# A change to a kernel

A Trainium2 kernel in Tile. Each change is traced through the code before it is run; then its result is given, and at the end why.

## The inputs

From the reference program:

~~~python
D_MODEL = 1024
BATCH = 1
SEQ = 256
DEPTH = 2
CHUNK = 64
EPS = 1e-6
ROPE_BASE = 10000.0
RET_HEADS = 4
RET_DIM = 128
RET_VDIM = 128
ATT_HEADS = 8
ATT_DIM = 64
ATT_LEFT_CHUNKS = 8
REL_CLIP = 128
REL_SIZE = CHUNK - 1 + REL_CLIP + 1
SB_HEADS = 16
SB_DIM = 64
SB_BLOCK = 128
N_EXPERTS = 16
N_GROUPS = 4
TOP_K = 2
D_EXPERT = 512
N_EVEN = (DEPTH + 1) // 2
N_ODD = DEPTH // 2
RET_W = RET_HEADS * RET_DIM
RET_VW = RET_HEADS * RET_VDIM
ATT_W = ATT_HEADS * ATT_DIM
EVEN_IN = 2 * RET_W + 2 * RET_VW + 3 * ATT_W
EVEN_MIX = RET_VW + ATT_W
EVEN_SPLITS = (RET_W, 2 * RET_W, 2 * RET_W + RET_VW, 2 * RET_W + 2 * RET_VW,
               2 * RET_W + 2 * RET_VW + ATT_W, 2 * RET_W + 2 * RET_VW + 2 * ATT_W)
SB_W = SB_HEADS * SB_DIM
ODD_IN = 3 * SB_W
HEAD_DIM = 64
ROPE_DIM = HEAD_DIM // 4
ROPE_THETA = 500000.0
Q_BLOCK = 128
FOX_HEADS = D_MODEL // (2 * HEAD_DIM)
NSA_HEADS = D_MODEL // (2 * HEAD_DIM)
NSA_KV_GROUPS = 2
NSA_HPG = NSA_HEADS // NSA_KV_GROUPS
def setup_inputs(seed=0):
    out = dict(first_inputs(seed))
    for name, value in second_inputs(seed + 1).items():
        if name != "x":
            out[name + "_2"] = value
    return out
def setup_inputs(seed=0):
    import zlib
    import numpy as np
    out = dict(_drawn_inputs(seed))
    spreads = {}
    factors = {'att_q_norm_g': 8.0,
     'att_k_norm_g': 3.837,
     'ev_cmp_pos_k_2': 29.431,
     'ev_cmp_pos_v_2': 4.089,
     'od_lambda_2': 8.0,
     'od_subln_g_2': 64.0,
     'att_rel_bias': 3.241}
    for name, (base, spread) in spreads.items():
        noise = np.random.default_rng([zlib.crc32(name.encode()), seed]).standard_normal(out[name].shape)
        drawn = base * np.exp(spread * noise) if base else spread * noise
        out[name] = __import__('jax').numpy.asarray(drawn.astype(out[name].dtype))
    for name, factor in factors.items():
        out[name] = (out[name] * factor).astype(out[name].dtype)
    return out
~~~

## The kernel

This version passes the check below. Parts that the changes do not touch are left out, as marked.

~~~python
import math
from collections import deque
from contextlib import ExitStack, contextmanager
import numpy as np
import concourse.bass as bass
import concourse.tile as tile
from concourse import mybir
from concourse._compat import with_exitstack
F32 = mybir.dt.float32
F32R = mybir.dt.float32r
BF16 = mybir.dt.bfloat16
I32 = mybir.dt.int32
# ... lines 13 to 17 left out
P = 128
D = 1024
S = 256
# ... lines 21 to 29 left out
FIRST = 2
# ... lines 31 to 56 left out
def shape_constants():
# ... lines 58 to 63 left out
    keep, ko = _pack([
# ... lines 65 to 67 left out
        ("before", np.tile(np.concatenate([np.arange(4)[None, :] > np.arange(4)[:, None],
                                           np.arange(4)[None, :] < np.arange(4)[:, None]], axis=1).reshape(1, 32), (P, 1))),
# ... lines 70 to 72 left out
        ("slots", np.tile(np.arange(1, 257), (P, 1))),
# ... lines 74 to 87 left out
    t = np.arange(S)
# ... lines 89 to 106 left out
    return {"keep": keep, "masks": masks, "sums": sums, "first": first, "hot": np.ascontiguousarray(hot)}, ko, fo
class Net:
    def __init__(self, ctx, tc, I, C, ko, fo):
        self.tc, self.nc, self.I, self.C = tc, tc.nc, I, C
# ... lines 111 to 114 left out
        self.ring = en(tc.tile_pool(name="ring", bufs=RING))
        self.hl = en(tc.tile_pool(name="hl", bufs=HL))
        self.sp = en(tc.tile_pool(name="sp", bufs=2))
# ... lines 118 to 124 left out
        self.stream, self.split_units, self.raws, self.live, self.hold = deque(), deque(), {}, 0, False
# ... lines 126 to 132 left out
    def phase(self, name, ring=0, shared=False):
# ... lines 134 to 150 left out
    def bank(self, shape, name="bk", dt=F32):
# ... lines 152 to 156 left out
        elif len(shape) == 4:
# ... lines 158 to 197 left out
    def plan_rows(self, W, ks=None):
# ... lines 199 to 208 left out
    def plan_out(self, W, order=None):
# ... lines 210 to 235 left out
        I = self.I
# ... lines 237 to 419 left out
    def hT_tiles(self):
        return (self.htp.tile([P, KD, S], F32R, tag="hThi", name="hThi"),
                self.htp.tile([P, KD, S], F32R, tag="hTlo", name="hTlo"))
# ... lines 423 to 431 left out
    def norm_cols(self, ps, hT, t, k0, A=None, B=None, both=False):
# ... lines 433 to 440 left out
        if B is None:
            f = self.sp.tile([P, 4, P], F32, tag="e1", name="hTf")
# ... lines 443 to 454 left out
        f = self.sp.tile([P, 4, P], F32, tag="e1", name="hTf")
# ... lines 456 to 503 left out
    def spread(self, ap, rs, scale=1.0):
        ps = self.bank([P, S], name="rsb")
# ... lines 506 to 508 left out
        R = ap.tile([P, S], F32, name="rsb")
# ... lines 510 to 533 left out
    def start(self):
        nc, I = self.nc, self.I
        self.kt = self.gp.tile([P, self.C["keep"].shape[1]], F32, name="kt")
# ... lines 537 to 552 left out
        cc = self.sp.tile([8, P], F32, tag="gt", name="cc")
        o, r, n = self.ko["inv2"]
        self.dma(cc, I["c"].rearrange("o (k p) -> (o k) p", p=P))
        self.dma(self.kt[:, 0:o + n], self.C["keep"][:, 0:o + n])
# ... lines 557 to 559 left out
    def biases(self):
        I = self.I
        v = self.sp.tile([P, P], F32, tag="e2", name="v1")
# ... lines 563 to 570 left out
    def vectors(self, ap):
        nc, I = self.nc, self.I
# ... lines 573 to 576 left out
        self.dma(self.kt[:, o:], self.C["keep"][:, o:])
# ... lines 578 to 598 left out
        mk = self.sp.tile([P, 4 * P], F32, tag="e2", name="mk")
# ... lines 600 to 621 left out
    def ada(self, n, aside=False):
        nc, I = self.nc, self.I
        for l, w, half in [self.ada_todo.popleft() for _ in range(n)]:
# ... lines 625 to 628 left out
            if aside:
                row = self.sp.tile([P, 512], F32, tag="gt", name="adarow")
            else:
                ps = self.bank([P, 512], name="ada")
            for r in range(2):
                raw = self.ada_raw.popleft() if self.ada_raw else self.ada_part(l, w, half, r)
                for j in range(4):
# ... lines 636 to 639 left out
                    elif r + j == 0:
# ... lines 641 to 644 left out
            if not aside:
                row = self.sp.tile([P, 512], F32, tag="gt", name="adarow")
# ... lines 647 to 676 left out
    def out_start(self, oT, W, ks, parts, order=None):
# ... lines 678 to 720 left out
    def add_gated(self, gate):
        nc = self.nc
        def done(t, ps):
            for c in range(2):
                tmp = self.sp.tile([P, 512], F32, tag="gt" if t else "e2", name="gt2")
# ... lines 726 to 730 left out
    def post_norm(self, ps, t, gbc, rs=None, out=None):
# ... lines 732 to 738 left out
        for c in range(2):
            tmp.append(self.sp.tile([P, 512], F32, tag="e2", name="gt2"))
# ... lines 741 to 782 left out
    def p_T(self, ap, p, bufs=2):
# ... lines 784 to 812 left out
    def rel_setup(self, ap):
        nc, I = self.nc, self.I
# ... lines 815 to 822 left out
        rbT = self.sp.tile([96, 2, 8], F32, tag="gt", name="rbT")
# ... lines 824 to 827 left out
        ext = self.sp.tile([8, 384], F32, tag="gt", name="rbE")
# ... lines 829 to 831 left out
    def mixer0(self):
        nc, I = self.nc, self.I
        W = I["even_w_in"][0]
        fo = self.fo
        with self.phase("m0") as ap:
            oT = ap.tile([P, KD, S], F32R, name="oTh"), ap.tile([P, KD, S], F32R, name="oTl")
# ... lines 838 to 874 left out
            def rotated(dst):
                def evac(t, ps):
                    v = ps.rearrange("p (h two d) -> p h two d", h=4, two=2)
                    t1 = self.sp.tile([P, 4, 2, 64], F32, tag="e1", name="e1")
                    t2 = self.sp.tile([P, 4, 2, 64], F32, tag="e2", name="e2")
# ... lines 880 to 893 left out
            def normed(i, g, scale):
                def evac(t, ps):
                    sq = self.sp.tile([P, 512], F32, tag="e1", name="e1")
# ... lines 897 to 902 left out
                    qn = self.sp.tile([P, 8, 64], F32, tag="e2", name="e2")
                    nc.vector.tensor_tensor(qn, ps.rearrange("p (h d) -> p h d", h=8),
                                            r.unsqueeze(2).to_broadcast([P, 8, 64]), op=ALU.mult)
                    if not att:
                        att["qk"] = self.sp.tile([P, 2, 4, S], F32, tag="xn", name="aqk", bufs=1)
# ... lines 908 to 969 left out
            for t in range(2):
                sq = self.sp.tile([P, 512], F32, tag="e1", name="e1")
# ... lines 972 to 975 left out
                g = self.sp.tile([P, 4, 128], F32, tag="e2", name="e2")
# ... lines 977 to 1003 left out
            def out(h):
# ... lines 1005 to 1007 left out
                o = self.bank([P, S], name="ao")
# ... lines 1009 to 1017 left out
    def router(self, l):
# ... lines 1019 to 1021 left out
        rwa = self.sp.tile([P, KD, NE], F32, tag="gt", name="rwa")
        self.rwp = self.sp.tile([P, KD, 2, NE], F32R, tag="e1", name="rwp")
# ... lines 1024 to 1027 left out
        rwb = self.sp.tile([P, KD, NE], F32, tag="gt", name="rwb")
# ... lines 1029 to 1033 left out
    def moe(self, l):
        nc, I, tc = self.nc, self.I, self.tc
# ... lines 1036 to 1038 left out
        with self.phase(f"moe{l}", MOE_RING, True) as mp:
# ... lines 1040 to 1046 left out
            kept = self.sp.tile([P, 4, 256], F32R, tag="gate", name="kept")
# ... lines 1048 to 1054 left out
            def logits(t):
# ... lines 1056 to 1060 left out
                lg[t] = self.sp.tile([2 * NE, P], F32, tag="gt", name="lg")
# ... lines 1062 to 1079 left out
            for t in range(2):
                scored(t)
            self.warm(WARM[2])
            nc.scalar.activation(sc, sc, AF.Sigmoid)
            parts(1)
            sel = mp.tile([P, 2, 16], F32, name="sel")
            V.tensor_tensor(sel, sc, rbias.unsqueeze(1).to_broadcast([P, 2, 16]), op=ALU.add)
            def rank(val, n, nm):
                c = self.sp.tile([P, n, 4, 8], F32, tag="gt", name=nm + "c")
                own = val.unsqueeze(3).to_broadcast([P, n, 4, 4])
                other = val.unsqueeze(2).to_broadcast([P, n, 4, 4])
                V.tensor_tensor(c[:, :, :, 0:4], other, own, op=ALU.is_gt)
                V.tensor_tensor(c[:, :, :, 4:8], other, own, op=ALU.is_ge)
                m = self.k("before").rearrange("p (a b) -> p a b", a=4).unsqueeze(1).to_broadcast([P, n, 4, 8])
                V.tensor_tensor(c, c, m, op=ALU.mult)
                r = mp.tile([P, n, 4], F32, name=nm + "r")
                V.tensor_reduce(r, c, axis=AX.X, op=ALU.add)
                return r
            sel4 = sel.rearrange("p t (g e) -> p (t g) e", e=4)
            pair = mp.tile([P, 8, 6], F32, name="pair")
            V.tensor_tensor(pair[:, :, 0:3], sel4[:, :, 0:3], sel4[:, :, 1:4], op=ALU.add)
            V.tensor_tensor(pair[:, :, 3:5], sel4[:, :, 0:2], sel4[:, :, 2:4], op=ALU.add)
            V.tensor_tensor(pair[:, :, 5:6], sel4[:, :, 0:1], sel4[:, :, 3:4], op=ALU.add)
            gs = mp.tile([P, 2, 4], F32, name="gs")
            V.tensor_reduce(gs.rearrange("p t g -> p (t g)"), pair, axis=AX.X, op=ALU.max)
            re = rank(sel4, 8, "e")
            rg = rank(gs, 2, "g")
            V.tensor_scalar(re, re, 1.5, None, op0=ALU.is_lt)
            pick = mp.tile([P, 2, 16], BF16, name="pick")
            V.scalar_tensor_tensor(pick.rearrange("p t (g e) -> p (t g) e", e=4),
                                   rg.rearrange("p t g -> p (t g)").unsqueeze(2).to_broadcast([P, 8, 4]), 0.5, re,
                                   op0=ALU.is_lt, op1=ALU.mult)
            pr = self.bank([P, 2, 16], name="pr")
            ones = self.b16["ones"]
            mm(pr[:, 0, :], self.b16["lexc"], pick[:, 0, :], start=True, stop=True)
            mm(pr[:, 1, :], ones, pick[:, 0, :], start=True, stop=False)
            mm(pr[:, 1, :], self.b16["lexc"], pick[:, 1, :], start=False, stop=True)
            rk = mp.tile([P, 2, 16], F32, name="rk")
            V.scalar_tensor_tensor(rk, pr, 1.0, pick, op0=ALU.add, op1=ALU.mult)
            pc = self.bank([1, 16], name="pc")
            mm(pc, ones[:, 0:1], pick[:, 0, :], start=True, stop=False)
            mm(pc, ones[:, 0:1], pick[:, 1, :], start=False, stop=True)
            self.warm(WARM[3])
            cnt = mp.tile([1, 8], F32, name="cnt")
            V.tensor_reduce(cnt, pc.rearrange("p (a b) -> p a b", b=2), axis=AX.X, op=ALU.max)
            for p in range(FIRST):
                V.tensor_tensor(cnt[:, 7:8], cnt[:, p:p + 1], cnt[:, 7:8], op=ALU.max)
            cnti = mp.tile([1, 8], I32, name="cnti")
            V.tensor_copy(cnti, cnt)
            cs = mp.tile([P, 2, 16], F32, name="cs")
            V.tensor_tensor(cs, sc, pick, op=ALU.mult)
            den = mp.tile([P, 2], F32, name="den")
            V.tensor_reduce(den, cs, axis=AX.X, op=ALU.add)
            V.reciprocal(den, den)
            V.tensor_tensor(cs, cs, den.unsqueeze(2).to_broadcast([P, 2, 16]), op=ALU.mult)
            ch = mp.tile([P, 2, 16], F32R, name="ch")
            cl = mp.tile([P, 2, 16], F32R, name="cl")
            self.split(cs, ch, cl)
            def hot(ps, c0, n):
                m, ohs = 2 * len(ps), []
                io = slots[:, c0:c0 + n].unsqueeze(1).to_broadcast([P, m, n])
                for t in range(2):
                    if m == 4:
                        oh = kept[:, t, :].rearrange("p (e s) -> p e s", e=m)
                    else:
                        oh = mp.tile([P, m, n], F32R, tag=f"oh{m}{t}", name="oh")
                    e = rk[:, t, 2 * ps[0]:2 * ps[0] + m].unsqueeze(2).to_broadcast([P, m, n])
                    V.tensor_tensor(oh, e, io, op=ALU.is_equal)
                    ohs.append(oh.rearrange("p e s -> p (e s)"))
                return ohs
            def gather(oh, hg, k0=0, k1=KD):
                n = hg.shape[2]
                per = min(512 // n, 4)
                for b0 in range(k0, k1, per):
                    ph = self.bank([P, per, n], name="ph")
                    for b in range(per):
                        for i, (t, xx) in enumerate(((0, xh), (0, xl), (1, xh), (1, xl))):
                            pin(mm(ph[:, b, :], xx[:, t, 128 * (b0 + b):128 * (b0 + b) + 128], oh[t],
                                   start=i == 0, stop=i == 3))
                    for b in range(per):
# ... lines 1160 to 1177 stand in the diff
                for i in range(P // m):
                    e = 2 * p + i % 2
                    nc.scalar.copy(ws[m * i:m * i + m, :], pw[m * i:m * i + m, e:e + 1])
                return Sm, ws
            def up(p, W):
                new = p % 2 == 0
                if new:
                    hg = self.sp.tile([P, KD, 256], F32, tag="xn", name="hg", bufs=1)
                    self.first = hot((p, p + 1), 0, 64), hg
                    gather(*self.first, 0, 4)
                oh, hg = self.first
                q = slice(128 * (p % 2), 128 * (p % 2) + 128)
                pg = self.bank([P, 512], name="pg")
                pu = self.bank([P, 512], name="pu")
                for w, pp in ((W[0], pg), (W[1], pu)):
                    for k in range(KD):
                        if new and w is W[0] and k == 4:
                            gather(oh, hg, 4, 8)
                        for j in range(2):
                            pin(mm(pp[64 * j:64 * j + 64, :], hg[:, k, q][:, 64 * j:64 * j + 64], w[j][k // 4][:, k % 4, :],
                                   start=k == 0, stop=k == KD - 1, tile_position=(0, 64 * j)))
                if self.pending:
                    self.pending()
                Sm, ws = places([oh[t][:, q] for t in range(2)], p, 0)
                hd = self.sp.tile([P, 512], F32, tag="e1", name="hd")
                nc.scalar.activation(hd, pg, AF.Silu)
                V.tensor_tensor(hd, hd, pu, op=ALU.mult)
                pt = self.bank([P, 4, P], name="hT")
                for k in range(4):
                    self.tr(pt[:, k, :], hd[:, 128 * k:128 * k + 128])
                hidT = self.sp.tile([P, 4, P], F32, tag="e2", name="hidT")
                V.tensor_copy(hidT, pt)
                return hidT, Sm, ws
            def scatter(py, t, c, Sm, eh, el):
                mm(py, Sm, eh, start=True, stop=False)
                mm(py, Sm, el, start=False, stop=True)
                xs = self.x[:, t, 512 * c:512 * c + 512]
                V.tensor_tensor(xs, xs, py, op=ALU.add)
            def down(W, hidT, Sm, ws, last=False):
                eo = self.htp.tile([P, 4, 512], F32R, tag="hThi", name="eo")
                po = [self.bank([P, 512], name="po") for c in range(2)]
                for k0 in (0, 2):
                    for c in range(2):
                        for k in range(k0, k0 + 2):
                            for j in range(2):
                                pin(mm(po[c][64 * j:64 * j + 64, :], hidT[:, k, 64 * j:64 * j + 64],
                                       W[2][j][k // 2][:, k % 2, 512 * c:512 * c + 512], start=k == 0, stop=k == 3,
                                       tile_position=(0, 64 * j)))
                eh, el = [eo[:, c, :] for c in range(2)], [eo[:, 2 + c, :] for c in range(2)]
                order = [(c, t) for c in range(2) for t in range(2)]
                def back(n=4):
                    for c, t in [order.pop(0) for i in range(n)]:
                        scatter(self.bank([P, 512], name="py"), t, c, Sm[:, 128 * t:128 * t + 128], eh[c], el[c])
                for c in range(2):
                    cs = slice(512 * c, 512 * c + 512)
                    of = self.sp.tile([P, 512], F32, tag="gt", name="of")
                    V.scalar_tensor_tensor(of, po[c], ws, gate[:, cs], op0=ALU.mult, op1=ALU.mult)
                    if last and c:
                        back(1)
                    nc.scalar.copy(eh[c], of)
                    lo = V.tensor_tensor(el[c], of, eh[c].bitcast(F32), op=ALU.subtract)
                    if last:
                        pin(lo)
                    if last and c == 0:
                        self.table("natural_log_exp_and_others")
                self.pending = back
                if last:
# ... lines 1245 to 1251 stand in the diff
                pp = self.bank([P, 512], name="pgu")
                for gu in ((0, 1),) if W else ((0,), (1,)):
                    w = W[:2] if W else [weights(src, 512, p, self.spare) if c in gu else None
                                         for c, src in enumerate(("exp_w_gate", "exp_w_up"))]
                    for k in range(KD):
                        for c in gu:
                            for j in range(2):
                                i = 2 * c + j
                                mm(pp[32 * i:32 * i + 32, :], hg[:, k, 32 * j:32 * j + 32], w[c][j][k // 4][:, k % 4, :],
                                   start=k == 0, stop=k == KD - 1, tile_position=(0, 32 * i))
# ... lines 1262 to 1268 stand in the diff
                for k in range(4):
                    self.tr(pt[:, k, :], hd[:, 128 * k:128 * k + 128])
# ... lines 1271 to 1277 stand in the diff
                    for i in range(4):
                        j, c = i % 2, i // 2
                        mm(po[32 * i:32 * i + 32, :], hidT[:, k, 32 * j:32 * j + 32],
                           w[j][k // 2][:, k % 2, 512 * c:512 * c + 512], start=k == 0, stop=k == 3,
                           tile_position=(0, 32 * i))
                of = self.sp.tile([P, 512], F32, tag="gt", name="of")
                for c in range(2):
                    h = slice(64 * c, 64 * c + 64)
                    V.scalar_tensor_tensor(of[h, :], po[h, :], ws[h, :], gate[h, 512 * c:512 * c + 512], op0=ALU.mult,
                                           op1=ALU.mult)
                if own:
                    eh, el = (self.sp.tile([P, 512], F32R, tag="e1", name="eoa") for i in range(2))
                else:
                    eo = self.htp.tile([P, 4, 512], F32R, tag="hThi", name="eo")
                    eh, el = eo[:, 0, :], eo[:, 1, :]
                self.split(of, eh, el)
                for c in range(2):
                    h = slice(64 * c, 64 * c + 64)
                    for t in range(2):
                        scatter(self.bank([P, 512], name="py"), t, c, Sm[h, 128 * t:128 * t + 128], eh[h, :], el[h, :])
            def rounds(p, r, W):
                if r < 7:
                    with tc.If(count > 32 + 32 * r):
                        if p == 7 and r == 1:
# ... lines 1302 to 1309 stand in the diff
                w = I[src][l, 2 * p], I[src][l, 2 * p + 1]
                n = w[0].shape[1]
                into = [t.rearrange("p (k n) -> p k n", n=n) for t in into or [self.slot([P, 2048]) for i in range(4)]]
                cut = [(j, k0) for k0 in range(0, w[0].shape[0], step) for j in range(2)]
                t = [self.fetch(raw, w[j][k0:k0 + step, :]) for raw, (j, k0) in zip(into, cut)]
# ... lines 1315 to 1335 stand in the diff
                    down(W, *own, True)
    def mixer1(self):
        nc, I = self.nc, self.I
        W = I["odd_w_in"][0]
        V, Sc = nc.vector, nc.scalar
        mm = nc.tensor.matmul
        with self.phase("m1", 1) as ap:
            oT = ap.tile([P, KD, S], F32R, name="oTh"), ap.tile([P, KD, S], F32R, name="oTl")
            hT = self.norm_T(self.x, *self.scale_shift(1, 0))
            part = {}
            nuinc = ap.tile([P, P], F32R, name="nuinc")
            nones = ap.tile([P, P], F32R, name="nones")
            def dense(g):
                qkv = self.room()[:, 0:1536].rearrange("p (i b s) -> p i b s", i=3, b=2)
                part[g] = qT, kT, v = [qkv[:, i] for i in range(3)]
                yield from self.lin_rows(hT, W[:, 2048 + 256 * g:2304 + 256 * g], lambda t, ps: self.copy(v[:, t, :], ps))
                yield from self.lin_cols(hT, W[:, 256 * g:256 * g + 256],
                                         lambda b, ps: Sc.activation(qT[:, b, :], ps, AF.Copy, scale=0.125))
                yield from self.lin_cols(hT, W[:, 1024 + 256 * g:1280 + 256 * g], lambda b, ps: self.copy(kT[:, b, :], ps))
            st = {}
            us = self.sp.tile([P, 5, 384], F32, tag="xn", name="us", bufs=1)
            def scores(i):
                if i % 4 == 0:
                    self.drain()
                    if i < 12:
                        self.todo.append(dense(i // 4 + 1))
                    else:
                        self.todo.append(self.out_start(oT, I["odd_w_out"][0], 6, [(0, 0), (0, 1), (1, 0)]))
                b, m = 64 * (i % 2), i % 4 // 2
                qT, kT, _ = part[i // 4]
                q, k = qT[b:b + 64, m, :], kT[b:b + 64, m, :]
                z = self.bank([P, 384], name="z")
                mm(z[:, 0:256], k[:, 0:128], q, start=True, stop=False)
                mm(z[:, 256:384], k[:, 128:256], q[:, 128:256], start=False, stop=False)
                self.add_mask(z, "stick")
                u = us[:, i % 5, :]
                V.tensor_scalar(u, z, 60.0, None, op0=ALU.min)
                Sc.activation(u, u, AF.Exp)
                Sc.activation(u, u, AF.Ln, bias=1.0)
                V.tensor_tensor(u, u, z, op=ALU.max)
                uh = ap.tile([P, 384], F32R, tag="uh", name="uh", bufs=2)
                ul = ap.tile([P, 384], F32R, tag="ul", name="ul", bufs=2)
                self.split(u, uh, ul)
                st[i] = z, uh, ul
            def sums(i):
                z, *uu = st[i]
                for u in uu:
                    mm(z[:, 0:256], nuinc, u[:, 0:256], start=False, stop=False, skip_group_check=True)
                    mm(z[:, 128:256], nones, u[:, 256:384], start=False, stop=False, skip_group_check=True)
                    mm(z[:, 256:384], nuinc, u[:, 256:384], start=False, stop=u is uu[1], skip_group_check=True)
                a = ap.tile([P, 384], F32, tag="a", name="a", bufs=2)
                Sc.activation(a, z, AF.Exp)
                st[i] = a
            def out(i):
                b, a = 64 * (i % 2), st[i]
                if i % 2 == 0:
                    st["o"] = self.bank([P, 256], name="so")
                o, v = st["o"], part[i // 4][2]
                vs = slice(64 * (i % 4), 64 * (i % 4) + 64)
                mm(o[b:b + 64, :], v[:, 0, vs], a[:, 0:256], start=True, stop=False, tile_position=(0, b))
                mm(o[b:b + 64, 128:256], v[:, 1, vs], a[:, 256:384], start=False, stop=True, tile_position=(0, b))
                if i % 2:
                    Sc.copy(oT[0][:, i // 2, :], o)
                    V.tensor_tensor(oT[1][:, i // 2, :], o, oT[0][:, i // 2, :].bitcast(F32), op=ALU.subtract)
                    self.ready = i // 2 + 1
            pin = self.tc.keep_in_program_order
            first = self.sp.tile([P, 2, P], F32, tag="e2", name="sums")
            pin(nc.gpsimd.dma_start(first, self.C["sums"][:, P:].rearrange("p (i q) -> p i q", i=2)))
            self.run(dense(0))
            self.flush()
            self.along(self.ada(8, True), ADA1)
            pin(V.tensor_copy(nones, first[:, 0, :]))
            pin(V.tensor_copy(nuinc, first[:, 1, :]))
            self.pipe(16, (scores, sums, out), 1.1)
            self.drain()
            self.settle()
            self.router(1)
            self.out_end(self.add_gated(self.gate[1, 2]), False)
    def rope_setup(self):
        nc = self.nc
# ... lines 1416 to 1447 left out
    def rope_rows(self, view, t, nh):
# ... lines 1449 to 1451 left out
        a = self.sp.tile([P, 4, nh, 8], F32, tag="e2", name="rope")
# ... lines 1453 to 1458 left out
    def mixer2(self):
        nc, I = self.nc, self.I
        V, Sc, G = nc.vector, nc.scalar, nc.gpsimd
        mm = nc.tensor.matmul
        W = I["ev_w_in_2"][0]
        with self.phase("m2") as ap:
# ... lines 1465 to 1473 left out
            nqT = ap.tile([P, 4, S], F32, name="nqT")
            kT2 = ap.tile([P, 2, S], F32, name="kT2")
# ... lines 1476 to 1479 left out
            fall = ap.tile([72, S], F32R, name="fall")
# ... lines 1481 to 1491 left out
            def dense(g):
                c0 = 256 * g
                if not fx:
                    fx["qk"] = self.sp.tile([P, 2, 4, S], F32, tag="xn", name="fqk", bufs=1)
# ... lines 1496 to 1510 left out
            def prepared(t):
# ... lines 1512 to 1515 left out
                qs = self.sp.tile([P, 4, 2, 64], F32, tag="gt", name="qs")
# ... lines 1517 to 1531 left out
            def forget():
# ... lines 1533 to 1542 left out
                pg = self.bank([72, S], name="fall")
# ... lines 1544 to 1549 left out
            def compressed():
# ... lines 1551 to 1557 left out
                pp = self.bank([P, 2, 16], name="posT")
                for i in range(2):
                    self.tr(pp[:, i, :], pos[:, i, :])
                V.tensor_copy(posT, pp)
                for i, (nm, c0) in enumerate((("k", 520), ("v", 648))):
# ... lines 1563 to 1568 left out
                    Y[nm] = self.sp.tile([P, 16, 2, 16], F32, tag="e1", name="Y")
# ... lines 1570 to 1581 left out
                for nm in "kv":
# ... lines 1583 to 1588 left out
                    part.append(self.sp.tile([P, P], F32, tag="e2", name="cpart"))
# ... lines 1590 to 1611 left out
                rep = self.sp.tile([P, 2, 4, 16], F32, tag="e2", name="rep")
# ... lines 1613 to 1639 left out
                pt = self.bank([P, S], name="csT")
# ... lines 1641 to 1655 left out
            def nout(i):
# ... lines 1657 to 1659 left out
                if br == 0:
                    cz["o"] = self.bank([P, S], name="no")
# ... lines 1662 to 1682 left out
            def out(h):
                if h % 2 == 0:
                    return
                o = self.bank([P, S], name="fo")
# ... lines 1687 to 1696 left out
            oT = ap.tile([P, KD, S], F32R, name="oTh"), ap.tile([P, KD, S], F32R, name="oTl")
# ... lines 1698 to 1705 left out
    def mixer3(self):
        nc, I = self.nc, self.I
        V, Sc, G = nc.vector, nc.scalar, nc.gpsimd
        mm = nc.tensor.matmul
        W = I["od_w_in_2"][0]
        lam_init = 0.8 - 0.6 * math.exp(-0.3 * 1)
        with self.phase("m3") as ap:
# ... lines 1713 to 1729 left out
            def dense(g):
                qT = ap.tile([P, 2, S], F32, tag="qT", name="qT", bufs=2)
                kT = ap.tile([P, 2, S], F32, tag="kT", name="kT", bufs=2)
                v = ap.tile([P, 2, 256], F32, tag="v", name="v", bufs=2)
                part[g] = qT, kT, v
                def rotated(dst, sc):
                    def evac(t, ps):
                        rows = self.sp.tile([P, 256], F32, tag="e1", name="e1")
# ... lines 1738 to 1774 left out
            def out(h):
# ... lines 1776 to 1785 left out
                def turn():
                    ps = self.bank([P, S], name="trr")
# ... lines 1788 to 1796 left out
            oT = ap.tile([P, KD, S], F32R, name="oTh"), ap.tile([P, KD, S], F32R, name="oTl")
# ... lines 1798 to 1819 left out
    def cross(self, l):
        nc, I = self.nc, self.I
        V, Sc = nc.vector, nc.scalar
        mm = nc.tensor.matmul
        with self.phase(f"ca{l}") as ap:
            kT, v = self.kv[:, 0], self.kv[:, 1]
            qT = ap.tile([P, 2, S], F32, name="qT")
            keys = self.memory_keys(l)
            hT, fs = self.norm_raw(ap, self.sand(l, 2),
                               (ap.tile([P, KD, S], F32R, name="hTh"), ap.tile([P, KD, S], F32R, name="hTl")),
                                   lambda t, hT: (next(keys), next(keys)))
            self.run(keys)
            oT = ap.tile([P, 2, S], F32R, name="oTh"), ap.tile([P, 2, S], F32R, name="oTl")
# ... lines 1833 to 1871 left out
            for t in range(2):
                oo = self.sp.tile([P, 512], F32, tag="e1", name="e1")
# ... lines 1874 to 1881 left out
    def ffn(self, l, out=None):
        nc, I = self.nc, self.I
        V, Sc = nc.vector, nc.scalar
        mm = nc.tensor.matmul
        with self.phase(f"ff{l}", 2) as ap:
# ... lines 1887 to 1907 left out
            fh = ap.tile([P, 2, S], F32R, name="fh")
            fl = ap.tile([P, 2, S], F32R, name="fl")
# ... lines 1910 to 1921 left out
            def up(f):
                pp = self.bank([P, 2, 256], name="pgu")
                for i, W in enumerate((wg, wu)):
                    wh, wl = self.unit(W)
                    for k in range(KD):
                        self.mm3(pp[:, i, :], (wh[:, k, :], wl[:, k, :]), (hi[:, k, :], lo[:, k, :]), k == 0, k == KD - 1)
                    self.free()
                g = ap.tile([P, 256], F32, tag="g", name="g", bufs=3)
                if not rsb:
                    rsb.append(self.spread(ap, rs))
                V.tensor_tensor(g, pp[:, 0, :], rsb[0], op=ALU.mult)
                Sc.activation(g, g, AF.Silu)
                V.tensor_tensor(g, g, pp[:, 1, :], op=ALU.mult)
                gh = ap.tile([P, 256], F32R, tag="gh", name="gh", bufs=6)
                gl = ap.tile([P, 256], F32R, tag="gl", name="gl", bufs=6)
                self.split(g, gh, gl)
                act[f] = gh, gl
            def down(f, t, cc=(0, 1)):
                if t == 0:
                    act[f] += self.unit(wd)
                gh, gl, wh, wl = act[f]
                ts = slice(128 * t, 128 * t + 128)
                for c in cc:
                    cs = slice(512 * c, 512 * c + 512)
                    self.mm3(y[t][c], (gh[:, ts], gl[:, ts]), (wh[:, 0, cs], wl[:, 0, cs]), f == 0, f == nf - 1,
                             f >= late)
                if t and 1 in cc:
                    self.free()
            late = nf - 4
            for f in range(2, nf + 1):
                if f == 2:
                    turned(0)
                if f < nf:
                    up(f)
                if f == 2:
                    turned(1)
                if f == nf:
                    down(late, 1)
                for d in ((0, 1) if f == 2 else (f - 1,)):
                    down(d, 0)
                    if d < late:
                        down(d, 1)
            self.post_norm(y[0], 0, gbc, (rs, rsd), out)
            self.hold = True
            for c in range(2):
                for f in range(late + 1, nf):
                    down(f, 1, (c,))
            self.post_norm(y[1], 1, gbc, (rs, rsd), out)
@with_exitstack
def tile_net(ctx, tc, I, C, ko, fo, out, stages=None):
    nc = tc.nc
    net = Net(ctx, tc, I, C, ko, fo)
    on = lambda s: stages is None or s in stages
# ... lines 1975 to 1992 left out
    with net.shared("x1"):
        if on("mix1"):
            net.mixer1()
        elif on("moe1"):
# ... lines 1997 to 2025 left out
    arrays, I = {}, {}
# ... lines 2027 to 2029 left out
        I[name] = nc.dram_tensor(f"in_{name}", a.shape, mybir.dt.from_np(a.dtype), kind="ExternalInput").ap()
# ... lines 2031 to 2040 left out
~~~

## The check

Each version is built for the chip and then run in the instruction-level simulator with its race detector on. The run must end, and the outputs must be finite and agree with the reference within bounds. A version can fail by a data race, a semaphore race, a deadlock, NaN or inf, wrong values, a read of memory that it has not written, or a refusal by the build. The simulator fills memory that was never written with NaN and refuses most reads of bytes that still belong to an earlier tile. Tile gives a tile its slot at its first write; tiles of one tag take their slots in the order in which the code first writes them, while other ready work may be reordered; a deadlock over slots is found when the kernel is built.

## Change 1, to the kernel above

~~~diff
--- before.py
+++ after.py
@@ -1160,18 +1160,18 @@
                         k = b0 + b
                         nc.scalar.activation(hg[:, k, :], ph[:, b, :], AF.Identity,
                                              scale=A[:, k:k + 1], bias=B[:, k:k + 1])
-            def places(oh, p, r, keep=True):
+            def places(oh, p, r):
                 pS = self.bank([P, 256], name="pS")
                 pw = self.bank([P, 16], name="pw")
                 for t in range(2):
                     self.tr(pS[:, 128 * t:128 * t + 128], oh[t].bitcast(F32))
                     mm(pw, oh[t], ch[:, t, :], start=t == 0, stop=False)
                     mm(pw, oh[t], cl[:, t, :], start=False, stop=t == 1)
-                if keep:
-                    Sm = kept[:, 3 if r else 2, :]
+                if not r:
+                    Sm = kept[:, 2, :]
                     ws = mp.tile([P, 1], F32, tag="ws", name="ws", bufs=3)
                 else:
-                    Sm = self.sp.tile([P, 256], F32R, tag="e1", name="Sma")
+                    Sm = self.sp.tile([P, 256], F32R, tag="e2", name="Sma")
                     ws = mp.tile([P, 1], F32, tag="wsa", name="wsa")
                 nc.scalar.copy(Sm, pS)
                 m = 32 if r else 64
@@ -1245,7 +1245,7 @@
                     back(3)
                     if l:
                         self.split_ahead(PRE)
-            def more_up(p, r, W, hidT, keep):
+            def more_up(p, r, W, hidT):
                 oh = hot((p,), 32 + 32 * r, 32)
                 hg = self.sp.tile([P, KD, 64], F32, tag="e1", name="hga")
                 gather(oh, hg)
@@ -1262,7 +1262,7 @@
                 twice = self.sp.tile([P, 2, 2, 64], F32R, tag="gt", name="ohd")
                 for t in range(2):
                     V.tensor_copy(twice[:, t], oh[t].unsqueeze(1).to_broadcast([P, 2, 64]))
-                Sm, ws = places([twice[:, t].rearrange("p c s -> p (c s)") for t in range(2)], p, r, keep)
+                Sm, ws = places([twice[:, t].rearrange("p c s -> p (c s)") for t in range(2)], p, r)
                 hd = self.sp.tile([P, 512], F32, tag="gt", name="hda")
                 nc.scalar.copy(hd, pp)
                 pt = self.bank([P, 4, P], name="hT")
@@ -1271,7 +1271,7 @@
                 nc.scalar.activation(hidT, pt[:, :, 0:64], AF.Silu)
                 V.tensor_tensor(hidT, hidT, pt[:, :, 64:128], op=ALU.mult)
                 return Sm, ws
-            def more_down(p, W, hidT, Sm, ws, own=False):
+            def more_down(p, W, hidT, Sm, ws, own):
                 po = self.bank([P, 512], name="po")
                 w = W[2] if W else weights("exp_w_down", 256, p, self.spare)
                 for k in range(4):
@@ -1302,8 +1302,8 @@
                             self.spare = [self.slot([P, 2048]) for i in range(4)]
                         for pp, w in [(p, W)] + [(e, None) for e in range(FIRST if p == 7 else 0)]:
                             hidT = self.sp.tile([P, 4, 64], F32, tag="gt", name="hidTa")
-                            Sm, ws = more_up(pp, r, w, hidT, False)
-                            more_down(pp, w, hidT, Sm, ws)
+                            Sm, ws = more_up(pp, r, w, hidT)
+                            more_down(pp, w, hidT, Sm, ws, p < 7)
                         rounds(p, r + 1, W)
             engines = (mybir.EngineType.PE, mybir.EngineType.DVE, mybir.EngineType.Activation)
             def weights(src, step, p, into=None):
@@ -1315,21 +1315,20 @@
                 return t[0::2], t[1::2]
             for p in range(8):
                 W = [weights("exp_w_gate", 512, p), weights("exp_w_up", 512, p), weights("exp_w_down", 256, p)]
-                if p >= FIRST:
-                    count = nc.values_load(cnti[0:1, p:p + 1], min_val=0, max_val=S,
-                                           engines=engines + (mybir.EngineType.SP,) * (p == 7))
-                own = up(p, W)
                 if p < FIRST:
-                    down(W, *own)
-                elif p < 7:
-                    hidT = self.sp.tile([P, 4, 64], F32, tag="e2", name="hidTb")
+                    down(W, *up(p, W))
+                    continue
+                count = nc.values_load(cnti[0:1, p:p + 1], min_val=0, max_val=S,
+                                       engines=engines + (mybir.EngineType.SP,) * (p == 7))
+                if p < 7:
                     with tc.If(count > 64):
-                        Sm, ws = more_up(p, 1, W, hidT, True)
+                        hidT = self.sp.tile([P, 4, 64], F32, tag="gt", name="hidTa")
+                        Sm, ws = more_up(p, 1, W, hidT)
+                        more_down(p, W, hidT, Sm, ws, True)
                         rounds(p, 2, W)
-                    down(W, *own)
-                    with tc.If(count > 64):
-                        more_down(p, W, hidT, Sm, ws, True)
+                    down(W, *up(p, W))
                 else:
+                    own = up(p, W)
                     rounds(p, 1, W)
                     self.turn, self.nload = [self.ring] * RING, 0
                     self.resume()
~~~

### Trace

1. The hunks in order.
- Hunk 1, `places`: `keep` is removed. For r=0, `Sm = kept[:, 2, :]` and `ws` of tag "ws" stay. For r≥1, `Sm` is always the `sp` tile "Sma" [P,256] F32R, moved from tag "e1" to "e2", with `ws` of tag "wsa". `kept[:, 3]` is no longer used.
- Hunks 2 and 3, `more_up`: `keep` is dropped from the signature and the call.
- Hunk 4, `more_down`: `own` loses its default.
- Hunk 5, `rounds`: `own` becomes `p < 7`. For p=2..6 `eh`/`el` now come from tag "e1" ("eoa") and not from `htp` tag "hThi".
- Hunk 6, main loop: for p=2..6 the whole If block (`more_up`, `more_down`, `rounds`) moves ahead of `up(p)`/`down`. Its `hidT` moves from "e2" outside the If to "gt" inside it. For p=7, `up` precedes `rounds` as before. For p<2, `down(W, *up(p, W))` is equivalent to the old code.

2. Signatures. `places(..., p, 0)` in `up` has three arguments. Both `more_up` calls have four, and both `more_down` calls pass `own`. `count` is loaded for p≥2 before any `tc.If`. All calls are well formed.

3. Is `self.pending` still safe? `down(p-1)` sets `self.pending = back`. That closure reads `Sm` = `kept[:, 2]` and `eh`/`el` of tile `eo` (tag "hThi"), and it runs only inside `up(p)`. The If for p now sits between the two, so that `eo` is live across the block. If the block asked for a "hThi" tile, it could wait for a reader placed after it. Hunk 5 prevents this: for p<7 `own` is true, so `eh, el = (self.sp.tile(... tag="e1", name="eoa") ...)`. For p=7, `up(7)` runs `self.pending()` before `rounds`, and `eo` is fully read before `rounds` takes "hThi". Closed by `p < 7`.

4. Does the block overwrite `kept` before `back` reads it? Inside the If, `hot((p,), ...)` has m=2 and takes `mp` tiles `oh20`/`oh21`, not `kept[:, t]`. `places` with r≥1 takes the else branch. So `kept[:, 0:2]` (needed by odd p from `self.first`) and `kept[:, 2]` are not written. In `up`, `self.pending()` stands before `places(..., p, 0)` rewrites `kept[:, 2]`, so Tile tracks that read before the write.

5. Tag "e1" (2 slots, `sp` has bufs=2) inside the If for p=2..6. Before the block, `hd` of `up(p-1)` is dead after its four transposes. `rwp` from `router` is read by the logits, before the loop; its readers are left out. In round r=1, `hga` takes one slot and is last read by the `mm(pp[32*i...], hg[:, k, ...])` lines. In `more_down`, `eh` and `el` need both slots together. `eh` takes the free slot, and `el` takes `hga`'s once `more_up`'s matmuls end. Had "Sma" stayed on "e1", three tiles would be live until `scatter`; hunk 1 moves it away. In round r=2, `hga` waits for the scatters of r=1, which are earlier in the code. No cycle forms.

6. Tag "e2" (2 slots). For p=2..6, `hidT` of `up(p-1)` is dead after `down(p-1)`'s matmuls, which precede the block. One "Sma" is written per round and dies at its scatters, so one tile is live at a time. For p=7, `own`'s `hidT` holds one slot until `down(W, *own, True)` after `rounds`. In r=1 the loop runs pp=7, 0, 1. "Sma" for pp=7 takes the second slot. "Sma" for pp=0 waits for pp=7's four scatters, which depend on nothing later, and pp=1 and r=2..6 behave the same way. At most 1+1=2 slots are needed. Sizes: "Sma" is 1 KiB per partition, below the 2 KiB of [P,512] F32 tiles on "e2", so nothing grows.

7. Tag "gt" (2 slots) with `hidTa`. `hidTa` is created first but gets its slot at its first write, `nc.scalar.activation(hidT, pt[:, :, 0:64], AF.Silu)`. The write order is `twice`, `hda`, `hidTa`, `of`.
- `twice` takes slot A and dies in `places`.
- `hda` takes slot B and dies at the transposes.
- `hidTa` takes A.
- `of` takes B once the transposes have read `hda`.

The `of` tiles of `down(p-1)` are dead after `scalar.copy` and the subtract, since `back` reads `eo` and not `of`. Two slots suffice at every point.

8. Tags "ws" and "wsa". "ws" (bufs=3) is now written only in `up`; `own`'s `ws` for p=7 lives across `rounds`, which uses "wsa". "wsa" is written by the four `scalar.copy` lines (m=32, all 128 partitions) and read in `more_down` of the same round. The pool depth of `mp` is left out, but one live tile at a time is enough. Tag "xn" (`hg`, bufs=1) is not requested inside the If, so odd p still finds `self.first`.

9. Reads before writes. The block for p reads, among others, `rk`, `slots`, `xh`, `xl`, `ch`, `cl`, `gate` and W. All except W are made before the loop, and `W` is fetched at the top of trip p. The block uses nothing from `up(p)`: `more_up` builds its own `oh`, `hg` and `pp`. Formerly `hidTb`, `Sm` and `ws` crossed from one If to a second; now they are written and read within one block. A skipped block leaves nothing unwritten for later code.

10. Values and coverage. `up` covers ranks 1..64. r=1 has c0=64 and covers 65..96 under `count > 64`. `rounds(p, 2)` tests `count > 96`, up to r=6, which tests `count > 224` and covers 225..256. These are unchanged. The additions into `self.x` by `scatter` are reordered; the gathers read `xh`/`xl`, so only fp32 rounding order moves. The matmul `mm(py, Sm[h,...], eh[h,:])` has both operands F32R at the same start partition, 0 or 64.

11. PSUM and weight slots. No bank is live on entry to the If for p=2..6: `po` of `down(p-1)` has been read into `of`, and `back` takes `py` later. That is no more pressure than before. The weights of p stay live through the block until their last readers in `up`/`down` after it. The ring handling in `slot`, `fetch` and `bank` is left out. The block now waits for W[2] earlier, which costs time only.

12. Weighing. No fault was found in the printed lines. The riskiest new accesses are "Sma" on "e2" beside `own`'s `hidT` at p=7, and the pending `eo` held across the If. The first is closed by each "Sma" dying at its own `scatter` calls. The second is closed by `more_down(pp, w, hidT, Sm, ws, p < 7)` and the literal `True`. The residual risk is a slot deadlock in the ring code that is left out. The forecast is a pass.

Verdict before the run: it passes the check (chance of passing: 85 in 100).

### Result

The version deadlocked.

~~~text
DeadlockException: Deadlock detected!
Tile w_10346 (needed by I-10347, InstDMACopy from kernel.py::185) is waiting for a slot of tag 'w' (without tag= or offset=, a tile's tag is its name) of pool 'ring' (bufs=5); all of that tag's slots are held by w_7440, w_7445, w_7446, w_7447, w_7448.
Tile Sma_7643 (needed by I-7546, BassTileConditionalBlock from kernel.py::1300) is waiting for a slot of tag 'e2' of pool 'sp' (bufs=2); only 1 of that tag's slots is held (by hidT_7544), but this control-flow block can't start until as many are free as its body uses.
If the tiles on a line above must be live at the same time, raise bufs= for their tag or give some of them another tag.
  line 2036, in kernel: with tile.TileContext(nc, schedule_with_timeline_sim=True) as tc:
~~~

## Trying a fix

The message's second line names the fault. "Sma_7643" waits for "e2", of which hidT_7544 holds one slot, and the block from line 1300, the `tc.If` of `rounds`, cannot start until as many are free as its body uses. Only p=7 has a `hidT` live there: `own = up(p, W)` writes it and `down(W, *own, True)` reads it after `rounds`. The body writes "Sma" for pp=7, 0 and 1, so it evidently wants both slots at its start. The block waits for `down`, and `down` for the block. The first line, w_10346 behind five held "w" slots, is likely a consequence. Hunk 1's `tag="e2"` set it off. "Sma" needs "e1" at p=7; at p=2..6 it needs "e2", because "eoa" takes both "e1" slots.

~~~diff
--- before.py
+++ after.py
@@ -1172,5 +1172,5 @@
                     ws = mp.tile([P, 1], F32, tag="ws", name="ws", bufs=3)
                 else:
-                    Sm = self.sp.tile([P, 256], F32R, tag="e2", name="Sma")
+                    Sm = self.sp.tile([P, 256], F32R, tag="e2" if FIRST <= p < 7 else "e1", name="Sma")
                     ws = mp.tile([P, 1], F32, tag="wsa", name="wsa")
                 nc.scalar.copy(Sm, pS)
~~~

Inside the p=7 block `places` sees pp=7, 0 or 1, so the body asks for no "e2" slot and may start beside `own`'s `hidT`. Its "e1" demand is "hga" and "Sma", as in the passing version; `hd` is dead by then and `more_down` takes `eo` from "hThi". Blocks p=2..6 keep "e2" for "Sma", with no `hidT` live across them. The remaining risk is a hidden slot wait or a race around the moved blocks, which looks small. Chance of passing: 87 in 100.

The patched version passed the check.

The run confirms that the p=7 block can be placed once its "Sma" tiles leave "e2"; it does not test p=2..6 apart from p=7, and the patched version was not run on a chip. The patch cures the fault. It gives up hunk 1's move to "e2" for p=7 only, where "Sma" shares "e1" with "hga" again.

## Why change 1 failed

The rule comes from the message: a control-flow block "can't start until as many are free as its body uses". The slots that the tiles used inside an If take (at most `bufs`) must thus all be free at its entry or already held by those tiles, beside those kept by other tiles of the tag held across it. Before the change `hidT` also lived across the p=7 block, but "Sma" was on "e1", and the only "e1" tile of `up`, `hd`, dies at its transposes.

On a chip. The build stops while the instructions are being ordered, so no program exists and nothing reaches a chip.

The trace in hindsight. Step 6 stood on the fault and closed it: "At most 1+1=2 slots are needed." It assumed that a tile inside `tc.If` takes a slot when one frees, as in straight-line code. Tile schedules an If block as one unit, so the count has to be made at its entry.

Step 3 treated a tile held across the block as a danger for "hThi"; step 6 saw the same pattern on "e2", but took one free slot to be enough. In the patched version no "Sma" made inside an If shares its tag with a `hidT` held across that If.

Step 12 is false in calling this risk closed by "each "Sma" dying at its own `scatter` calls". It also placed the remaining risk in the ring code.

To carry over. When a change alters which tiles are made inside `tc.If`, or which are held across it, list for each tag the tiles held from before the block to a reader after it. The slots left by those of them that the body does not itself use must be as many as the body uses (at most `bufs`), even where fewer tiles of the body are live at one moment.
